# A change to a kernel

A Trainium2 kernel in raw Bass. Each change is traced through the code before it is run; then its result is given, and at the end why.

## The inputs

From the reference program:

~~~python
D_MODEL = 1024
BATCH = 1
SEQ = 256
DEPTH = 2
CHUNK = 64
WINDOW = 128
WINDOW_CHUNKS = WINDOW // CHUNK
EPS = 1e-6
NEG_INF = -1e30
N_Q_HEADS = 8
N_KV_HEADS = 2
HEAD_DIM = 64
ATTN_WIDTH = N_Q_HEADS * HEAD_DIM
KV_WIDTH = N_KV_HEADS * HEAD_DIM
GLA_HEADS = 4
GLA_WIDTH = D_MODEL - ATTN_WIDTH
GLA_HEAD_V = GLA_WIDTH // GLA_HEADS
GLA_KEY_WIDTH = GLA_WIDTH // 2
GLA_HEAD_K = GLA_KEY_WIDTH // GLA_HEADS
GATE_RANK = 16
GATE_TAU = 16.0
D_FF = 2816
IN_COLS = ATTN_WIDTH + 2 * KV_WIDTH + 2 * GLA_KEY_WIDTH + GLA_WIDTH + GATE_RANK + GLA_WIDTH
kernel_name = "hymba_swa_sink_gla_macaron"
_drawn_inputs = setup_inputs
def setup_inputs(seed: int = 0) -> dict:
    key = jax.random.key(seed)
    ks = jax.random.split(key, 24)
    nrm = lambda k, shape, scale: jax.random.normal(k, shape, jnp.float32) * scale
    gain = lambda k, shape: 1.0 + 0.02 * jax.random.normal(k, shape, jnp.float32)
    L, D, F = DEPTH, D_MODEL, D_FF
    return {
        "x": jax.random.normal(ks[0], (BATCH, SEQ, D), jnp.float32),
        "ffn1_norm": gain(ks[1], (L, D)),
        "ffn1_w_gate": nrm(ks[2], (L, D, F), D ** -0.5),
        "ffn1_w_up": nrm(ks[3], (L, D, F), D ** -0.5),
        "ffn1_w_down": nrm(ks[4], (L, F, D), F ** -0.5),
        "mix_norm": gain(ks[5], (L, D)),
        "w_in": nrm(ks[6], (L, D, IN_COLS), D ** -0.5),
        "attn_sinks": nrm(ks[7], (L, N_Q_HEADS), 0.5),
        "attn_out_norm": gain(ks[8], (L, ATTN_WIDTH)),
        "gla_gate_up": nrm(ks[9], (L, GATE_RANK, GLA_KEY_WIDTH), GATE_RANK ** -0.5),
        "gla_gate_bias": nrm(ks[10], (L, GLA_KEY_WIDTH), 0.1),
        "gla_out_norm": gain(ks[11], (L, GLA_HEAD_V)),
        "w_out": nrm(ks[12], (L, D, D), D ** -0.5),
        "ffn2_norm": gain(ks[13], (L, D)),
        "ffn2_w_gate": nrm(ks[14], (L, D, F), D ** -0.5),
        "ffn2_w_up": nrm(ks[15], (L, D, F), D ** -0.5),
        "ffn2_w_down": nrm(ks[16], (L, F, D), F ** -0.5),
        "final_norm": gain(ks[17], (D,)),
    }
def setup_inputs(seed=0):
    import zlib
    import numpy as np
    out = dict(_drawn_inputs(seed))
    spreads = {}
    factors = {'ffn1_norm': 3.634,
     'attn_out_norm': 13.384,
     'gla_gate_bias': 2.728,
     'gla_out_norm': 20.429,
     'ffn2_norm': 6.114,
     'final_norm': 8.248,
     'attn_sinks': 4.845}
    for name, (base, spread) in spreads.items():
        noise = np.random.default_rng([zlib.crc32(name.encode()), seed]).standard_normal(out[name].shape)
        drawn = base * np.exp(spread * noise) if base else spread * noise
        out[name] = __import__('jax').numpy.asarray(drawn.astype(out[name].dtype))
    for name, factor in factors.items():
        out[name] = (out[name] * factor).astype(out[name].dtype)
    return out
~~~

## The kernel

This version passes the check below. Parts that the changes do not touch are left out, as marked.

~~~python
from contextlib import ExitStack
import concourse.bass as bass
from concourse import mybir
F32 = mybir.dt.float32
F32R = mybir.dt.float32r
I32 = mybir.dt.int32
ALU = mybir.AluOpType
ACT = mybir.ActivationFunctionType
AX = mybir.AxisListType
P = 128
SEQ = 256
D = 1024
DEPTH = 2
KT = D // P
TT = SEQ // P
FF = 2816
UC = 256
GROUPS = FF // UC
FT = UC // P
CHUNK = 64
NCH = SEQ // CHUNK
HEADS = 8
HD = 64
GH = 4
DK = 64
RANK = 16
TAU = 16.0
EPS = 1e-6
SLOT = KT * UC
WIDE = UC + RANK
C_Q, C_K = 0, 512
C_QG, C_KG, C_VG, C_RG = 768, 1024, 1280, 1808
G_MIX, G_FFN2, G_NEXT = 0, KT, 2 * KT
G_ATT = 3 * KT
G_BIAS = G_ATT + 4
G_GLA = G_BIAS + 2
G_SINK = G_GLA + 1
G_UP = G_SINK + HEADS
NPAR = G_UP + 256
SEEN = 320
K_DIST, K_MASK, K_ID = 0, SEEN, SEEN + P
NCST = K_ID + P
FU = 3 * GROUPS
MU = 15
LU = 2 * FU + MU
FFN_TURN = (0, (FU + MU) // 3)
MIX_TURN = FU // 3
TURNS = LU // 3
FIRST = [(0,), (1,), (2, 3), (4, 5), (6, 7)]
LAST = len(FIRST) - 1
QUEUED = 2
WO_K = [(0,), (1,), (2, 3), (4,), (5,), (6, 7)]
WIDTH = [SLOT, KT * WIDE] + [SLOT] * 7 + [D * len(ks) for ks in WO_K]
(M_KV, M_V1, M_Q0, M_Q1, M_QG, M_KG, M_V0, M_R0, M_R1, M_WO) = range(10)
PAIRED = [M_Q0, M_Q1, M_WO, M_WO + 1, M_WO + 2]
STEP = 32
STACK = 3 * STEP
BLOCKS = ((1, 64, 192), (0, 256, 128))
ST = 1
WARM = 11
SETS = 6
KEEP = 10
ENDS = [(0, 2), (2, 4), (4, 5), (5, 6), (6, 8)]
RS = 8
MAGIC = float(0x5F3759DF)
def head(s):
    return s // 2 + 4 * (s % 2)
def trunk(nc, xt, par_d, gain0_d, cst_d, fg, fu, fd, w_in, w_out, out):
    ctx = ExitStack()
    with ctx:
        def sb(name, shape, dt=F32):
            return ctx.enter_context(nc.sbuf_tensor(name, shape, dt))
        def sem(name):
            return ctx.enter_context(nc.semaphore(name))
# ... lines 75 to 123 left out
        S = sb("S", [P, HEADS, 3 * P])
        PT = sb("PT", [P, HEADS, 3 * P])
# ... lines 126 to 128 left out
        L = sb("L", [P, HEADS, 2])
# ... lines 130 to 132 left out
        AT = sb("AT", [P, 8, P])
        Sta = sb("Sta", [P, 3, 2, P])
        sg = sb("sg", [P, 4, SEQ])
        at32 = work[:, 0:4, :]
        o_tok = work[:, 4:8, :].rearrange("p (t a) c -> p t (a c)", t=TT)
        o_sq = sq[:, 4:8, :].rearrange("p (t a) c -> p t (a c)", t=TT)
        sg_tok = sg[:, :, :].rearrange("p (t a) c -> p t (a c)", t=TT)
        def o_tile(tt, h):
            return ps[1 + h % 2][:, tt * UC + h // 2 * P:tt * UC + (h // 2 + 1) * P]
        at_parts = h_parts[:, :, :, :].rearrange("p (a b) f t -> p a (b f) t", a=2)
        mixhi = [at_parts[:, 0, k, :] for k in range(4)] + [xhi[:, k, :] for k in range(4, KT)]
        mixlo = [at_parts[:, 1, k, :] for k in range(4)] + [xlo[:, k, :] for k in range(4, KT)]
        ps = [ctx.enter_context(nc.psum_tensor(f"ps{i}", [P, 512], F32)) for i in range(8)]
        acc = [ps[4 + i][:, :].rearrange("p (m t) -> p m t", m=2) for i in range(4)]
        def tiles(bank):
            return ps[bank][:, :].rearrange("p (m t) -> p m t", m=2)
        def split_views(slot, width, halves):
            r, h, lo = raw[:, slot, 0:width], whi[:, slot, 0:width], wlo[:, slot, 0:width]
            if halves:
                r = r.rearrange("p (h n c) -> p h n c", h=2, c=HD)
                h, lo = (w.rearrange("p (n h c) -> p h n c", h=2, c=HD) for w in (h, lo))
            return r, h, lo
        ident = cst[:, K_ID:K_ID + P]
        dist = cst[:, K_DIST:K_DIST + SEEN]
        mask = cst[:, K_MASK:K_MASK + P].bitcast(I32)
# ... lines 158 to 186 left out
        ss_done = sem("ss_done")
        rs_step = sem("rs_step")
        eps_in = sem("eps_in")
        rb_ps = sem("rb_ps")
        rb_done = sem("rb_done")
        a_done, silu_done, u_done, h_done, hhi_done, hlo_done = (
# ... lines 193 to 218 left out
        def first_piece(q, u, ks, signal):
            w, c = ((fg[0], 0), (fu[0], 0), (fg[0], UC), (fu[0], UC))[u]
            q.dma_start(raw[:, u % 3, ks[0] * UC:(ks[-1] + 1) * UC].rearrange("p (k c) -> p k c", k=len(ks)),
                        w[0, ks[0] * P:(ks[-1] + 1) * P, c:c + UC].rearrange("(k p) c -> p k c", p=P)
                        ).then_inc(signal, 16)
        @block.sync
        def _(sp):
            def load(slot, turn, src, width, shape):
                sp.wait_ge(lo_done, 3 * turn + slot - 2)
                sp.sem_inc(waits_met, 1)
                dst = raw[:, slot, 0:width]
                if shape:
                    dst = dst.rearrange(*shape[0], **shape[1])
                sp.dma_start(dst, src).then_inc(loaded[slot], 16)
            by_k = (("p (k c) -> p k c",), dict(k=KT))
            by_f = (("p (k c) -> p k c",), dict(k=FT))
            def up_unit(w, l, g):
                return w[bass.ds(l, 1), :, bass.ds(g * UC, UC)].rearrange("a (k p) c -> p (a k) c", p=P)
            def down_unit(w, l, g):
                return w[bass.ds(l, 1), bass.ds(g * UC, UC), :].rearrange("a (k p) c -> p (a k) c", p=P)
            def group0(f, l, turn):
                load(0, turn, up_unit(fg[f], l, 0), SLOT, by_k)
                load(1, turn, up_unit(fu[f], l, 0), SLOT, by_k)
            def group(f, l, g, turn):
                load(2, turn + g - 1, up_unit(fg[f], l, g), SLOT, by_k)
                load(0, turn + g, up_unit(fu[f], l, g), SLOT, by_k)
                load(1, turn + g, down_unit(fd[f], l, g - 1), SLOT, by_f)
# ... lines 246 to 252 left out
            for p in range(KT // 2):
                if p + 1 < LAST:
                    sp.wait_ge(lo_piece, 3 * (p + 1) + 1)
                else:
                    sp.wait_ge(lo_done, 1)
                sp.sem_inc(waits_met, 1)
                first_piece(sp, 3, (2 * p, 2 * p + 1), s_fourth[p])
            for l in range(DEPTH):
# ... lines 261 to 267 left out
                if l:
                    sp.wait_ge(up_step, 2 * l)
                else:
                    sp.wait_ge(s_set, SETS)
                sp.sem_inc(waits_met, 1)
# ... lines 273 to 282 left out
                for i in range(MU):
# ... lines 284 to 286 left out
                    elif i in PAIRED:
                        if i in (M_Q0, M_Q1):
                            c = C_Q + (i - M_Q0) * P
                            dst = raw[:, i % 3, 0:SLOT].rearrange("p (h k c) -> p h k c", h=2, k=KT)
                            halves = [(dst[:, h], wi[:, :, c + h * 4 * HD:c + h * 4 * HD + P]) for h in range(2)]
                        else:
                            ks = WO_K[i - M_WO]
                            wo = w_out[bass.ds(l, 1), 0:512, :].rearrange("a (h j p) c -> h p (a j) c", h=2, p=HD)
                            halves = [(raw[HD * h:HD * h + HD, i % 3, 0:WIDTH[i]].rearrange(
                                "p (k c) -> p k c", k=len(ks)), wo[h, :, ks[0]:ks[-1] + 1, :]) for h in range(2)]
                        sp.wait_ge(lo_done, 3 * (tm + i // 3) + i % 3 - 2)
# ... lines 298 to 300 left out
                        continue
                    else:
                        ks = WO_K[i - M_WO]
                        shape = (("p (k c) -> p k c",), dict(k=len(ks)))
# ... lines 305 to 321 left out
        def _(pe):
            def three(o, w_hi, w_lo, x_hi, x_lo, start, stop):
                pe.matmul(o, w_hi, x_hi, start=start, stop=False, skip_group_check=True)
                pe.matmul(o, w_hi, x_lo, start=False, stop=False, skip_group_check=True)
                return pe.matmul(o, w_lo, x_hi, start=False, stop=stop, skip_group_check=True)
            def split_ready(slot, turn):
                pe.wait_ge(lo_done, 3 * turn + slot + 1)
            def weights(slot, k, per, a, n):
                return (whi[:, slot, k * per + a:k * per + a + n], wlo[:, slot, k * per + a:k * per + a + n])
            def sum_of(m, alone):
                return tiles(2)[:, 0, :] if alone and m == KT - 1 else acc[m // 2][:, m % 2, :]
            def up_tile(o, slot, ft):
                for k in range(KT):
                    w_hi, w_lo = weights(slot, k, UC, ft * P, P)
                    last = three(o, w_hi, w_lo, xhi[:, k, :], xlo[:, k, :], k == 0, k == KT - 1)
                return last
            def up(slot, turn, bank):
                split_ready(slot, turn)
                for ft in range(FT):
                    last = up_tile(tiles(bank)[:, ft, :], slot, ft)
                last.then_inc(unit_done, 1)
            def down(slot, turn, hb, first, alone=False, halves=False):
                if halves:
                    pe.wait_ge(half_split, 1)
                else:
                    split_ready(slot, turn)
                for ft in range(FT):
                    if halves and ft:
                        split_ready(slot, turn)
                    for m in range(KT):
                        w_hi, w_lo = weights(slot, ft, D, m * P, P)
                        last = three(sum_of(m, alone), w_hi, w_lo, hhi[hb][:, ft, :], hlo[hb][:, ft, :],
                                     first and ft == 0 and (m % 2 == 0 or (alone and m == KT - 1)), False)
                last.then_inc(unit_done, 1)
            def finish(slot, turn, per_k, x_hi, x_lo):
                split_ready(slot, turn)
                for m in range(KT):
                    for n, (h, lo) in enumerate(zip(x_hi, x_lo)):
                        w_hi, w_lo = weights(slot, n, per_k, m * P, P)
                        last = three(sum_of(m, False), w_hi, w_lo, h, lo, False, n == len(x_hi) - 1)
                    if m == KT - 1:
                        last.then_inc(unit_done, 1)
                    elif m % 2:
                        last.then_inc(acc_pair, 1)
            def finish_two(turn, grp):
                def add(m, slot, ft, stop=False):
                    w_hi, w_lo = weights(slot, ft, D, m * P, P)
                    return three(sum_of(m, True), w_hi, w_lo, hhi[slot - 1][:, ft, :], hlo[slot - 1][:, ft, :], False, stop)
                split_ready(1, turn)
                for m in range(KT):
                    add(m, 1, 0)
                for ms in ((0, 1), (2, 3), (4, 5), (6,), (7,)):
                    for m in ms:
                        last = add(m, 1, 1)
                    if ms[0] == 0:
                        pe.wait_ge(hlo_done, grp + GROUPS)
                        split_ready(2, turn)
                    elif ms[0] == KT - 1:
                        last.then_inc(unit_done, 1)
                    for m in ms:
                        add(m, 2, 0)
                        last = add(m, 2, 1, stop=True)
                    last.then_inc(unit_done if ms[0] == KT - 1 else acc_pair, 1)
            def square_sums(v):
                pe.wait_ge(sqsum_done, v + 1)
                for t in range(TT):
                    last = pe.matmul(ps[3][:, t:t + 1], sqsum[:, t * P:(t + 1) * P], ones[:, 0:1],
                                     start=True, stop=True, skip_group_check=True)
                last.then_inc(ss_done, 1)
            def spread(o, call, y, n):
                pe.wait_ge(rs_step, RS * (call + 1))
                for i in range(n):
                    last = pe.transpose(o[i // 4][:, i % 4 * P:(i % 4 + 1) * P], y[:, i:i + 1].to_broadcast([P, P]), ident)
                return last
            def half_rows(bank):
                for _ in range(2):
                    pe.matmul(ps[bank][:, 0:P], ident[0:HD, :], ident[0:HD, :],
                              start=True, stop=True, skip_group_check=True)
            def spread_r(call, y):
                spread([ps[3][:, 256:512]], call, y, TT).then_inc(rb_ps, 1)
            def up_pairs(bank, slot, v):
                for p in range(KT // 2):
                    for ft in range(FT):
                        for k in (2 * p, 2 * p + 1):
                            if ft == 0:
                                pe.wait_ge(xlo_done, KT * v + k + 1)
                            w_hi, w_lo = weights(slot, k, UC, ft * P, P)
                            last = three(tiles(bank)[:, ft, :], w_hi, w_lo, xhi[:, k, :], xlo[:, k, :],
                                         k == 0 and ft == 0, k == KT - 1)
                last.then_inc(unit_done, 1)
            def piece_hi(u, p, bank):
                if p < LAST:
                    pe.wait_ge(hi_piece, 3 * p + u + 1)
                else:
                    pe.wait_ge(hi_done, u + 1)
                for k in FIRST[p]:
                    for ft in range(FT):
                        pe.matmul(tiles(bank)[:, ft, :], weights(u, k, UC, ft * P, P)[0], xhi[:, k, :],
                                  start=k == 0 and ft == 0, stop=False, skip_group_check=True)
            def piece_lo(u, p, bank):
                for k in FIRST[p]:
                    pe.wait_ge(xlo_done, k + 1)
                    for ft in range(FT):
                        pe.matmul(tiles(bank)[:, ft, :], weights(u, k, UC, ft * P, P)[0], xlo[:, k, :],
                                  start=False, stop=False, skip_group_check=True)
                if p < LAST:
                    pe.wait_ge(lo_piece, 3 * p + u + 1)
                else:
                    split_ready(u, 0)
                for k in FIRST[p]:
                    for ft in range(FT):
                        last = pe.matmul(tiles(bank)[:, ft, :], weights(u, k, UC, ft * P, P)[1], xhi[:, k, :],
                                         start=False, stop=k == KT - 1, skip_group_check=True)
                if p == LAST:
                    last.then_inc(unit_done, 1)
                elif u == 0:
                    last.then_inc(first_free, 1)
            def first_units():
                for p in range(len(FIRST)):
                    piece_hi(0, p, 2)
                    if p < 2:
                        piece_hi(1, p, 7)
                    piece_lo(0, p, 2)
                    if p == LAST:
                        square_sums(0)
                    if p >= 2:
                        piece_hi(1, p, 7)
                    piece_hi(2, p, 0)
                    piece_lo(1, p, 7)
                    if p == LAST:
                        pe.wait_ge(s_cst, 16)
                        spread_r(0, rs_y)
                        half_rows(5)
                    piece_lo(2, p, 0)
                for p in range(KT // 2):
                    if p < KT // 2 - 1:
                        pe.wait_ge(lo_piece, 3 * LAST + p + 1)
                    else:
                        split_ready(0, 1)
                    for ft in range(FT):
                        for k in (2 * p, 2 * p + 1):
                            w_hi, w_lo = weights(0, k, UC, ft * P, P)
                            last = three(tiles(1)[:, ft, :], w_hi, w_lo, xhi[:, k, :], xlo[:, k, :],
                                         k == 0 and ft == 0, k == KT - 1)
                last.then_inc(unit_done, 1)
            def begin_ffn(v, t):
                split_ready(0, t)
                up_pairs(2, 0, v)
                split_ready(1, t)
                pe.wait_ge(resid_up, 4 * (v + 1))
                up_tile(tiles(7)[:, 0, :], 1, 0)
                square_sums(v)
                up_tile(tiles(7)[:, 1, :], 1, 1).then_inc(unit_done, 1)
            def ffn(f, l):
                t = l * TURNS + FFN_TURN[f]
                v = 3 * l + 2 * f
                grp = (2 * l + f) * GROUPS
                if l == 0 and f == 0:
                    first_units()
                else:
                    split_ready(2, t)
                    up_tile(tiles(0)[:, 0, :], 2, 0)
                    spread_r(5 * l + 4 * f, rs_y)
                    up_tile(tiles(0)[:, 1, :], 2, 1).then_inc(unit_done, 1)
                    up(0, t + 1, 1)
                pe.wait_ge(hlo_done, grp + 1)
                if f:
                    pe.wait_ge(resid_up, 4 * (3 * l + 3))
                else:
                    pe.wait_ge(resid_up, 4 * (3 * l + 1))
                alone = f == 1 and l == DEPTH - 1
                down(1, t + 1, 0, True, alone, l == 0 and f == 0)
                if l == 0 and f == 0:
                    half_rows(3)
                with pe.Fori(2, GROUPS - alone) as g:
                    pe.wait_ge(a_done, grp + g)
                    up(2, t + g - 1, 0)
                    pe.wait_ge(u_done, grp + g)
                    up(0, t + g, 1)
                    pe.wait_ge(hlo_done, grp + g)
                    down(1, t + g, 0, False, alone)
                if alone:
                    g = GROUPS - 1
                    pe.wait_ge(a_done, grp + g)
                    up(2, t + g - 1, 0)
                    pe.wait_ge(u_done, grp + g)
                    up(0, t + g, 1)
                    pe.wait_ge(hlo_done, grp + g)
                    finish_two(t + g, grp)
                    return
                pe.wait_ge(hlo_done, grp + GROUPS)
                finish(2, t + GROUPS - 1, D, [hhi[1][:, i, :] for i in range(FT)],
                       [hlo[1][:, i, :] for i in range(FT)])
            def project(i, t, o, between=None):
                slot, turn = i % 3, t + i // 3
                split_ready(slot, turn)
                for ft in range(FT):
                    last = up_tile(o[:, ft, :], slot, ft)
                    if ft == 0 and between:
                        between()
                last.then_inc(unit_done, 1)
            def project_tokens(i, t, outs, between=None):
                slot, turn = i % 3, t + i // 3
                split_ready(slot, turn)
                per = WIDTH[i] // KT
                for tt in range(TT):
                    for k in range(KT):
                        w_hi, w_lo = weights(slot, k, per, 0, per)
                        x = slice(tt * P, (tt + 1) * P)
                        last = three(outs[tt], xhi[:, k, x], xlo[:, k, x], w_hi, w_lo, k == 0, k == KT - 1)
                    if tt == 0 and between:
                        between()
                last.then_inc(unit_done, 1)
            def scores(s, l):
                j, b, bank = s // 2, HD * (s % 2), 4 + s % 4
                if s >= 4:
                    pe.wait_ge(S_ev, HEADS * l + s - 3)
                for t, a, n in BLOCKS:
                    last_key = (t + 1) * P
                    last = pe.matmul(ps[bank][:, a:a + n], qT[b:b + HD, j, t * P:(t + 1) * P],
                                     kv[b:b + HD, 0, last_key - n:last_key],
                                     start=True, stop=True, skip_group_check=True)
                last.then_inc(sc_ps, 1)
            def turn_probs(s, l):
                bank = 5 + s % 3
                pe.wait_ge(pn_done, HEADS * l + s + 1)
                if s < 3:
                    pe.wait_ge(S_ev, HEADS * (l + 1))
                else:
                    pe.wait_ge(pt_ev, HEADS * l + s - 2)
                for b in range(3):
                    last = pe.transpose(ps[bank][:, b * P:(b + 1) * P], S[:, s, b * P:(b + 1) * P], ident)
                last.then_inc(pt_ps, 1)
            def mix(l):
# ... lines 556 to 563 left out
                def rank_tokens():
                    pe.wait_ge(rb_done, v + 1)
                    pe.wait_ge(lr_hi, 2 * ev)
                    pe.wait_ge(lr_lo, ev)
                    for tt in range(TT):
                        last = pe.transpose(ps[3][0:STACK, tt * P:(tt + 1) * P], lr_tok[:, tt, :], ident)
                    last.then_inc(lr_ps, 1)
                project(M_Q0, t, tiles(7), rank_tokens)
                pe.wait_ge(kv_ev, ev)
                pe.wait_ge(lr_ev, ev)
                for tt in range(TT):
                    last = pe.transpose(ps[3][:, tt * P:(tt + 1) * P], kv[:, 1, tt * P:(tt + 1) * P], ident)
                last.then_inc(vt_ps, 1)
                pe.wait_ge(up_step, 2 * ev)
                for j in range(2):
                    last = pe.matmul(tiles(4)[:, j, :], up_w[:, j * P:(j + 1) * P], glr[:, :],
                                     start=True, stop=True, skip_group_check=True)
                last.then_inc(logit_ps, 1)
                project(M_Q1, t, tiles(0))
# ... lines 583 to 597 left out
                for j in range(2):
                    for tt in range(TT):
                        for h in (2 * j, 2 * j + 1):
                            b, c = DK * (h % 2), (2 * j + tt) * P
                            last = pe.matmul(ps[3 + h % 2][:, c:c + P], ke[b:b + DK, j, tt * P:(tt + 1) * P],
                                             qe[b:b + DK, j, tt * P:(tt + 1) * P],
                                             start=True, stop=True, skip_group_check=True)
                            if j == 1 and tt == TT - 1:
                                last.then_inc(A_ps, 1)
                pe.wait_ge(qg_ev, ev)
                pe.wait_ge(kend_done, ev)
                for j in range(2):
                    for tt in range(TT):
                        last = pe.transpose(ps[1][:, (2 * j + tt) * P:(2 * j + tt + 1) * P],
                                            kend[:, j, tt * P:(tt + 1) * P], ident)
                last.then_inc(ket_ps, 1)
                for s in range(HEADS):
                    turn_probs(s, l)
                for j in range(4):
                    bank = (7, 5)[j // 2]
                    pe.wait_ge(pt_ev, HEADS * l + max(2 * j + 2, (6, 7)[j // 2]))
                    for s in (2 * j, 2 * j + 1):
                        b = HD * (s % 2)
                        o = tiles(bank)[b:b + HD, j % 2, :]
                        pe.matmul(o[:, 0:P], va[:, 0, b:b + HD], PT[:, s, 2 * P:3 * P],
                                  start=True, stop=True, skip_group_check=True)
                        pe.matmul(o[:, P:2 * P], va[:, 0, b:b + HD], PT[:, s, 0:P],
                                  start=True, stop=False, skip_group_check=True)
                        last = pe.matmul(o[:, P:2 * P], va[:, 1, b:b + HD], PT[:, s, P:2 * P],
                                         start=False, stop=True, skip_group_check=True)
                    if j % 2:
                        last.then_inc(pv_ps, 1)
# ... lines 630 to 633 left out
                for c in range(3):
                    if c == 1:
                        pe.wait_ge(A_ev, 2 * ev)
                        pe.sem_inc(waits_met, 1)
                    for h in range(GH):
                        j, b, r = h // 2, DK * (h % 2), CHUNK * (c % 2)
                        o = ps[(6, 4, 6)[c]][b:b + DK, (c // 2 * 2 + j) * P:(c // 2 * 2 + j + 1) * P]
                        last = pe.matmul(o, ket[r:r + CHUNK, 2 * j + c // 2, b:b + DK],
                                         vg[r:r + CHUNK, c // 2, h * P:(h + 1) * P],
                                         start=True, stop=True, skip_group_check=True)
                last.then_inc(upd_ps, 1)
                def attention_sums():
                    pe.wait_ge(asum_done, ev)
                    for tt in range(TT):
                        last = pe.matmul(ps[3][:, tt:tt + 1], sqsum_a[:, tt * P:(tt + 1) * P], ones[:, 0:1],
                                         start=True, stop=True, skip_group_check=True)
                    last.then_inc(ass_done, 1)
                project_tokens(M_R0, t, [ps[0][:, 0:UC], ps[0][:, UC:2 * UC]], attention_sums)
                pe.wait_ge(kg_ev, ev)
                for tt in range(TT):
                    for h in range(GH):
                        pe.matmul(o_tile(tt, h), AT[:, 4 * (h % 2) + 2 * (h // 2) + tt, :], vg[:, tt, h * P:(h + 1) * P],
                                  start=tt == 0 and h < 2, stop=False, skip_group_check=True)
                spread([ps[3][:, 256:512]], 5 * l + 2, rs_y, TT).then_inc(rA_ps, 1)
                pe.wait_ge(st_done, 5 * ev)
                for c in range(1, NCH):
                    for h in range(GH):
                        j, b, r = h // 2, DK * (h % 2), CHUNK * (c % 2)
                        last = pe.matmul(o_tile(c // 2, h)[r:r + CHUNK, :], qe[b:b + DK, j, c * CHUNK:(c + 1) * CHUNK],
                                         Sta[b:b + DK, c - 1, j, :], start=False, stop=True, skip_group_check=True)
                        if c == NCH - 1 and h >= 2:
                            last.then_inc(o_ps, 1)
                pe.wait_ge(sg_done, 4 * l + 2)
                project_tokens(M_R1, t, [ps[0][:, 0:UC], ps[0][:, UC:2 * UC]])
                pe.wait_ge(at_ev, 2 * ev)
                for i in range(M_WO, MU - 1):
                    slot, turn = i % 3, t + i // 3
                    split_ready(slot, turn)
                    ks = WO_K[i - M_WO]
                    if ks[0] < 4:
                        pe.wait_ge(mlo_done, 4 * l + 1 + ks[0] // 2)
                    else:
                        pe.wait_ge(mlo_done, 4 * l + 3)
                    for n, k in enumerate(ks):
                        for m in range(KT):
                            w_hi, w_lo = weights(slot, n, D, m * P, P)
                            last = three(acc[m // 2][:, m % 2, :], w_hi, w_lo, mixhi[k], mixlo[k],
                                         k == 0 and m % 2 == 0, False)
                    last.then_inc(unit_done, 1)
                    if i == M_WO + 1:
                        pe.wait_ge(og_done, 2 * ev)
                        for h in range(GH):
                            for tt in range(TT):
                                last = pe.transpose(ps[3 * (h // 2)][:, (h % 2 * TT + tt) * P:(h % 2 * TT + tt + 1) * P],
                                                    o_tok[:, tt, h * P:(h + 1) * P], ident)
                            if h % 2:
                                last.then_inc(og_ps, 1)
                        half_rows(1)
                pe.wait_ge(mlo_done, 4 * ev)
                i, ks = MU - 1, WO_K[-1]
                finish(i % 3, t + i // 3, D, [mixhi[k] for k in ks], [mixlo[k] for k in ks])
            pe.sem_inc(unit_done, ST)
            pe.wait_ge(s_set, 1)
            for _ in range(WARM):
                pe.matmul(ps[3][:, 0:P], ones[:, :], ones[:, :], start=True, stop=True, skip_group_check=True)
            pe.wait_ge(s_set, SETS)
            for l in range(DEPTH):
                ffn(0, l)
                mix(l)
                begin_ffn(3 * l + 2, l * TURNS + FFN_TURN[1])
                ffn(1, l)
                if l < DEPTH - 1:
                    begin_ffn(3 * (l + 1), (l + 1) * TURNS)
            def column_sums(squares, first=False, last=False):
                for t in range(TT):
                    done = pe.matmul(ps[3][:, t:t + 1], squares[:, t * P:(t + 1) * P], ones[:, 0:1],
                                     start=first and t == 0, stop=last, skip_group_check=True)
                return done
            def tile_sums(m, **flags):
                pe.wait_ge(sq_done, 2 * (3 * DEPTH - 1) + m - 2)
                return column_sums(sq[:, m, :], **flags)
            tile_sums(6, first=True)
            pe.wait_ge(sqsum_done, 3 * DEPTH + 1)
            column_sums(sqsum[:, :])
            tile_sums(7, last=True).then_inc(ss_done, 1)
            for _ in range(KEEP):
                pe.transpose(ps[1][:, 0:P], ident, ident)
            spread_r(5 * DEPTH, rs_y)
            spread([ps[0]], 5 * DEPTH, rs_y, TT).then_inc(rb_ps, 1)
        @block.scalar
        def _(act):
            def split_hi(slot, turn, width=SLOT, halves=False):
                act.wait_ge(loaded[slot], 16 * (turn if slot else turn - 1))
                act.wait_ge(unit_done, ST + 3 * turn + slot - 2)
                r, h, _ = split_views(slot, width, halves)
                nc.scalar.activation(h, r, ACT.Copy).then_inc(hi_done, 1)
            def first_hi(u, p):
                act.wait_ge(s_piece[u][p], 16)
                c = slice(FIRST[p][0] * UC, (FIRST[p][-1] + 1) * UC)
                nc.scalar.activation(whi[:, u, c], raw[:, u, c], ACT.Copy
                                     ).then_inc(hi_piece if p < LAST else hi_done, 1)
            def fourth_hi(p):
                act.wait_ge(s_fourth[p], 16)
                if p + 1 < LAST:
                    act.wait_ge(first_free, p + 2)
                else:
                    act.wait_ge(unit_done, ST + 1)
                c = slice(2 * p * UC, (2 * p + 2) * UC)
                nc.scalar.activation(whi[:, 0, c], raw[:, 0, c], ACT.Copy
                                     ).then_inc(hi_piece if p < KT // 2 - 1 else hi_done, 1)
            def half_hi(ft):
                act.wait_ge(loaded[1], 16)
                act.wait_ge(unit_done, ST + 2)
                c = slice(ft * D, (ft + 1) * D)
                nc.scalar.activation(whi[:, 1, c], raw[:, 1, c], ACT.Copy).then_inc(hi_done if ft else half_up, 1)
            def gains(v, gain):
                for p in range(KT // 2):
                    act.wait_ge(resid_up, 4 * v + p + 1)
                    for m in (2 * p, 2 * p + 1):
                        nc.scalar.activation(xhi[:, m, :], resid[:, m, :], ACT.Copy,
                                             scale=gain[:, m:m + 1]).then_inc(xhi_done, 1)
            def squares():
                for half in range(2):
                    four = slice(4 * half, 4 * half + 4)
                    nc.scalar.activation(sq[:, four, :], resid[:, four, :], ACT.Square).then_inc(sq_done, 1)
            def silu(n):
                act.wait_ge(a_done, n + 1)
                nc.scalar.activation(s32[:, :, :], a32[:, :, :], ACT.Silu).then_inc(silu_done, 1)
            def h_hi(hb, n, turn=None):
                act.wait_ge(h_done, n + 1)
                if turn is not None:
                    act.wait_ge(unit_done, ST + 3 * turn + 2)
                nc.scalar.activation(hhi[hb][:, :, :], h32[:, :, :], ACT.Copy).then_inc(hhi_done, 1)
            def ffn(f, l, after):
                t = l * TURNS + FFN_TURN[f]
                grp = (2 * l + f) * GROUPS
                if l or f:
# ... lines 771 to 773 left out
                    h_hi(0, grp)
                else:
                    silu(0)
                    half_hi(0)
# ... lines 778 to 790 left out
            def mix(l):
                t = l * TURNS + MIX_TURN
                ev = l + 1
                def split_mix(i):
                    if i in PAIRED:
                        in_slot = [u for u in PAIRED if u % 3 == i % 3]
                        act.wait_ge(half_loaded[i % 3], 16 * (len(in_slot) * l + in_slot.index(i) + 1))
                    split_hi(i % 3, t + i // 3, WIDTH[i], halves=i in (M_Q0, M_Q1))
                def v_out(i, outs):
                    act.wait_ge(unit_done, ST + 3 * t + i + 1)
                    h = UC * (i == M_V1)
                    for tt in range(TT):
                        nc.scalar.activation(vg[:, tt, h:h + UC], outs[tt], ACT.Copy, scale=rcol[:, tt:tt + 1]
                                             ).then_inc(v_ev, 1)
                split_mix(2)
                squares()
                split_mix(3)
                act.wait_ge(rs_step, RS * (5 * l + 2))
                act.wait_ge(unit_done, ST + 3 * t + M_V1 + 1)
                for tt in range(TT):
# ... lines 811 to 834 left out
                def exps(half):
                    act.wait_ge(nm_done, 2 * l + half + 1)
                    for s in range(4 * half, 4 * half + 4):
                        for tt, a, n in BLOCKS:
                            e = nc.scalar.activation(S[:, s, a:a + n], S[:, s, a:a + n], ACT.Exp,
                                                     bias=nm[:, s, tt:tt + 1], accum_out=L[:, s, tt:tt + 1])
                        e.then_inc(exp_done, 1)
                    act.wait_ge(ds_done, 2 * l + half + 1)
                    nc.scalar.activation(es[:, 4 * half:4 * half + 4, :], ds[:, 4 * half:4 * half + 4, :],
                                         ACT.Exp).then_inc(es_done, 1)
                def probs_out(s):
                    act.wait_ge(pt_ps, HEADS * l + s + 1)
                    nc.scalar.copy(PT[:, s, :], ps[5 + s % 3][:, 0:3 * P]).then_inc(pt_ev, 1)
# ... lines 848 to 864 left out
                def gate_out(i):
                    act.wait_ge(unit_done, ST + 3 * t + i + 1)
                    c = UC * (i == M_R1)
                    for tt in range(TT):
                        nc.scalar.activation(sg_tok[:, tt, c:c + UC], ps[0][:, tt * UC:(tt + 1) * UC], ACT.Silu,
                                             scale=rcol[:, tt:tt + 1]).then_inc(sg_done, 1)
# ... lines 871 to 876 left out
                for p in range(2):
                    act.wait_ge(o_ps, 2 * l + p + 1)
                    for h in (p, p + 2):
                        for tt in range(TT):
                            e = nc.scalar.activation(o_sq[:, tt, h * P:(h + 1) * P], o_tile(tt, h), ACT.Square,
                                                     accum_out=osum[:, GH * tt + h:GH * tt + h + 1])
                    e.then_inc(osq_done, 1)
                gate_out(M_R1)
# ... lines 885 to 910 left out
                def to_mixer():
                    split_hi(0, t0 + MIX_TURN, WIDTH[0])
                    split_hi(1, t0 + MIX_TURN, WIDTH[1])
                    act.wait_ge(s_par, 16 * (l + 1))
                    gains(3 * l + 1, par[:, G_MIX:G_MIX + KT])
# ... lines 916 to 923 left out
                def to_next():
                    if l < DEPTH - 1:
                        split_hi(0, t0 + TURNS)
                        split_hi(1, t0 + TURNS)
                        gains(3 * l + 3, par[:, G_NEXT:G_NEXT + KT])
                        split_hi(2, t0 + TURNS)
                        squares()
                ffn(1, l, to_next)
            v = 3 * DEPTH
            def scaled(m):
                nc.scalar.activation(work[:, m, :], resid[:, m, :], ACT.Copy,
                                     scale=par[:, G_NEXT + m:G_NEXT + m + 1]).then_inc(scaled_done, 1)
            for n, ms in enumerate(((0, 1), (2, 3), (4, 5), (6,), (7,))):
# ... lines 937 to 939 left out
                for m in ((0, 1), (2, 3), (), (4,), (5, 6, 7))[n]:
                    scaled(m)
            act.wait_ge(rb_ps, v + 2)
            nc.scalar.copy(rB[:, :], ps[0][:, 0:256]).then_inc(r_copied, 1)
            for n in (2, 4):
# ... lines 945 to 948 left out
        def _(dve):
            def split_lo(slot, turn, width=SLOT, halves=False):
                dve.wait_ge(hi_done, 3 * turn + slot + 1)
                r, h, lo = split_views(slot, width, halves)
                nc.vector.tensor_tensor(lo, r, h.bitcast(F32), ALU.subtract).then_inc(lo_done, 1)
            def gain_lo(v, m, gain):
                dve.wait_ge(xhi_done, KT * v + m + 1)
                nc.vector.scalar_tensor_tensor(out=xlo[:, m, :], in0=resid[:, m, :], scalar=gain[:, m:m + 1],
                                               in1=xhi[:, m, :].bitcast(F32), op0=ALU.mult, op1=ALU.subtract
                                               ).then_inc(xlo_done, 1)
            def first_lo(u, p):
                if p < LAST:
                    dve.wait_ge(hi_piece, 3 * p + u + 1)
                else:
                    dve.wait_ge(hi_done, u + 1)
                c = slice(FIRST[p][0] * UC, (FIRST[p][-1] + 1) * UC)
                nc.vector.tensor_tensor(wlo[:, u, c], raw[:, u, c], whi[:, u, c].bitcast(F32), ALU.subtract
                                        ).then_inc(lo_piece if p < LAST else lo_done, 1)
            def fourth_lo(p):
                if p < KT // 2 - 1:
                    dve.wait_ge(hi_piece, 3 * LAST + p + 1)
                else:
                    dve.wait_ge(hi_done, 4)
                c = slice(2 * p * UC, (2 * p + 2) * UC)
                nc.vector.tensor_tensor(wlo[:, 0, c], raw[:, 0, c], whi[:, 0, c].bitcast(F32), ALU.subtract
                                        ).then_inc(lo_piece if p < KT // 2 - 1 else lo_done, 1)
            def half_lo(ft):
                if ft:
                    dve.wait_ge(hi_done, 5)
                else:
                    dve.wait_ge(half_up, 1)
                c = slice(ft * D, (ft + 1) * D)
                nc.vector.tensor_tensor(wlo[:, 1, c], raw[:, 1, c], whi[:, 1, c].bitcast(F32), ALU.subtract
                                        ).then_inc(lo_done if ft else half_split, 1)
            def residual(v, last_unit, scale, gain):
                for p in range(KT // 2):
                    if p < 3:
                        dve.wait_ge(acc_pair, 3 * (v - 1) + p + 1)
                    else:
                        dve.wait_ge(unit_done, ST + last_unit + 1)
                    x = resid[:, 2 * p:2 * p + 2, :]
# ... lines 990 to 995 left out
                gain_lo(v, KT - 1, gain)
            def rsqrt(call, s, n, count, y):
                base, a = RS * call, rs_a[:, 0:n]
                scale = 0.375 * count ** 0.5
                def then(k, ins):
                    ins.then_inc(rs_step, 1)
                    if k < RS:
                        dve.wait_ge(rs_step, base + k)
                then(1, nc.vector.tensor_scalar(y.bitcast(I32), s.bitcast(I32), -0.5, MAGIC, ALU.mult, ALU.add))
                then(2, nc.vector.tensor_tensor(a, y, y, ALU.mult))
# ... lines 1006 to 1016 left out
            def add_eps(o, x, y, count):
                return nc.vector.scalar_tensor_tensor(out=o, in0=x, scalar=EPS * count / P, in1=y,
                                                      op0=ALU.add, op1=ALU.add)
            def norm_r(v, call, y):
                dve.wait_ge(ss_done, v + 1)
                rsqrt(call, ps[3][:, 0:TT], TT, D, y[:, 0:TT])
            def flat(a, b):
                return sq[:, a:b, :].rearrange("p m t -> p (m t)")
            def sum_squares(v, steps):
                dve.wait_ge(sq_done, 2 * v)
                nc.vector.tensor_tensor(flat(0, 4), flat(0, 4), flat(4, 8), ALU.add).then_inc(sum_step, 1)
                dve.wait_ge(sum_step, steps + 1)
                nc.vector.tensor_tensor(flat(0, 2), flat(0, 2), flat(2, 4), ALU.add).then_inc(sum_step, 1)
                dve.wait_ge(sum_step, steps + 2)
                add_eps(sqsum[:, :], sq[:, 0, :], sq[:, 1, :], D).then_inc(sqsum_done, 1)
            def norm_b(v):
                dve.wait_ge(rb_ps, v + 1)
                nc.vector.tensor_copy(rB[:, :], ps[3][:, 256:512]).then_inc(rb_done, 1)
            def r_tiles(n):
                return rB[:, :].unsqueeze(1).to_broadcast([P, n, SEQ])
            def gate_out(n, unit, bank=0):
                dve.wait_ge(unit_done, ST + unit + 1)
                nc.vector.tensor_tensor(a32[:, :, :], tiles(bank), r_tiles(2), ALU.mult).then_inc(a_done, 1)
            def up_out(n, unit, bank=1):
                dve.wait_ge(unit_done, ST + unit + 1)
                nc.vector.tensor_tensor(u32[:, :, :], tiles(bank), r_tiles(2), ALU.mult).then_inc(u_done, 1)
                dve.wait_ge(u_done, n + 1)
                dve.wait_ge(silu_done, n + 1)
                nc.vector.tensor_tensor(h32[:, :, :], s32[:, :, :], u32[:, :, :], ALU.mult).then_inc(h_done, 1)
            def h_lo(hb, n):
                dve.wait_ge(hhi_done, n + 1)
                nc.vector.tensor_tensor(hlo[hb][:, :, :], h32[:, :, :], hhi[hb][:, :, :].bitcast(F32),
                                        ALU.subtract).then_inc(hlo_done, 1)
            def stacked_weights(l):
                dve.wait_ge(s_up, 48 * (l + 1))
                if l:
                    dve.wait_ge(logit_ps, l)
                nc.vector.tensor_copy(up_w[:, :], up32[:, :]).then_inc(up_step, 1)
                dve.wait_ge(up_step, 2 * l + 1)
                low = slice(2 * STEP, STACK)
                nc.vector.tensor_tensor(up_w[low, :], up32[low, :], up_w[low, :].bitcast(F32),
                                        ALU.subtract).then_inc(up_step, 1)
            def ffn(f, l, v, after):
                t = l * TURNS + FFN_TURN[f]
                grp = (2 * l + f) * GROUPS
                if l or f:
# ... lines 1063 to 1069 left out
                    h_lo(0, grp)
                else:
                    fourth_lo(0)
                    norm_r(0, 0, rs_y)
# ... lines 1074 to 1098 left out
            def mix(l):
# ... lines 1100 to 1102 left out
                def split_mix(i):
                    split_lo(i % 3, t + i // 3, WIDTH[i], halves=i in (M_Q0, M_Q1))
                def done(i):
                    dve.wait_ge(unit_done, ST + 3 * t + i + 1)
# ... lines 1107 to 1122 left out
                nc.vector.tensor_copy(glr[:, :], ps[3][0:STACK, 0:SEQ]).then_inc(lr_ev, 1)
                def q_out(half, bank):
                    nc.vector.scalar_tensor_tensor(out=qT[:, 2 * half:2 * half + 2, :], in0=tiles(bank),
                                                   scalar=HD ** -0.5, in1=r_tiles(2), op0=ALU.mult, op1=ALU.mult
                                                   ).then_inc(q_ev, 1)
                done(M_Q0)
# ... lines 1129 to 1132 left out
                def biased(s):
                    dve.wait_ge(sc_ps, HEADS * l + s + 1)
                    nc.vector.scalar_tensor_tensor(out=S[:, s, 64:384], in0=dist, scalar=2.0 ** -(head(s) + 1),
                                                   in1=ps[4 + s % 4][:, 64:384], op0=ALU.mult, op1=ALU.add
                                                   ).then_inc(S_ev, 1)
# ... lines 1138 to 1148 left out
                for j in range(2):
                    b4 = bb[:, j, :].rearrange("p (c t) -> p c t", c=NCH)
                    d = nc.vector.tensor_tensor(bd[:, j, :].rearrange("p (c t) -> p c t", c=NCH),
                                                b4[:, :, CHUNK - 1:CHUNK].to_broadcast([P, NCH, CHUNK]), b4,
                                                ALU.subtract)
                d.then_inc(bd_done, 1)
                sink = par[:, G_SINK:G_SINK + HEADS].unsqueeze(2).to_broadcast([P, HEADS, 2])
                def maxima(half):
                    h = slice(4 * half, 4 * half + 4)
# ... lines 1158 to 1201 left out
                for b in range(2):
                    dve.wait_ge(A_ps, 2 * l + b + 1)
                    dve.sem_inc(waits_met, 1)
                    nc.vector.copy_predicated(AT[:, 4 * b:4 * b + 4, :], mask.unsqueeze(1).to_broadcast([P, 4, P]),
                                              ps[3 + b][:, :].rearrange("p (a t) -> p a t", a=4)).then_inc(A_ev, 1)
                split_mix(8)
# ... lines 1208 to 1242 left out
                rsqrt(5 * l + 3, rs_v[:, :], 8, P, rs_y[:, 0:8])
                dve.wait_ge(rs_step, RS * (5 * l + 4))
                dve.wait_ge(sg_done, 4 * ev)
                for tt in range(TT):
                    for h in range(GH):
                        c = slice(h * P, (h + 1) * P)
                        e = nc.vector.scalar_tensor_tensor(out=o_tok[:, tt, c], in0=o_tile(tt, h),
                                                           scalar=rs_y[:, GH * tt + h:GH * tt + h + 1],
                                                           in1=sg_tok[:, tt, c], op0=ALU.mult, op1=ALU.mult)
# ... lines 1252 to 1293 left out
                def to_mixer():
                    split_lo(0, t0 + MIX_TURN, WIDTH[0])
                    dve.wait_ge(s_par, 16 * (l + 1))
                    residual(3 * l + 1, 3 * (t0 + MIX_TURN) - 1, 0.5, par[:, G_MIX:G_MIX + KT])
                    split_lo(1, t0 + MIX_TURN, WIDTH[1])
                def to_next():
                    if l < DEPTH - 1:
                        split_lo(0, t0 + TURNS)
                        residual(3 * l + 3, 3 * (t0 + TURNS) - 1, 0.5, par[:, G_NEXT:G_NEXT + KT])
                        split_lo(1, t0 + TURNS)
                        sum_squares(3 * l + 3, 7 * l + 8)
                        split_lo(2, t0 + TURNS)
# ... lines 1306 to 1313 left out
            v = 3 * DEPTH
            def last_residual(a, b, bank):
                x = resid[:, a:b, :]
                nc.vector.scalar_tensor_tensor(out=x, in0=tiles(bank)[:, 0:b - a, :], scalar=0.5, in1=x,
                                               op0=ALU.mult, op1=ALU.add).then_inc(resid_up, 1)
# ... lines 1319 to 1331 left out
            rsqrt(5 * DEPTH, ps[3][:, 0:TT], TT, D, rs_y[:, 0:TT])
            dve.wait_ge(rb_ps, v + 1)
            dve.wait_ge(scaled_done, KT)
            for n, (a, b) in enumerate(ENDS[:-1]):
# ... lines 1336 to 1340 left out
            def add(o, a, b):
                return nc.gpsimd.tensor_tensor(o, a, b, ALU.add)
            def flat(a, b):
                return sq[:, a:b, :].rearrange("p m t -> p (m t)")
# ... lines 1345 to 1357 left out
    def tiles(g):
        return np.ascontiguousarray(g.reshape(-1, P).T)
# ... lines 1360 to 1375 left out
    for tt, a, n in BLOCKS:
# ... lines 1377 to 1385 left out
def kernel(**inputs):
# ... lines 1387 to 1396 left out
    ap = {n: nc.dram_tensor(f"in_{n}", v.shape, F32, kind="ExternalInput").ap() for n, v in arrays.items()}
    out = nc.dram_tensor("out_x", (P, KT, SEQ), F32, kind="ExternalOutput").ap()
# ... lines 1399 to 1404 left out
~~~

## The check

Each version is built for the chip and then run in the instruction-level simulator with its race detector on. The run must end, and the outputs must be finite and agree with the reference within bounds. A version can fail by a data race, a semaphore race, a deadlock, NaN or inf, wrong values, a read of memory that it has not written, or a refusal by the build. The simulator fills memory that was never written with NaN and refuses most reads of bytes that still belong to an earlier tile. The race detector takes semaphore waits and drains, with what follows from them, as order. Queue order serves between TensorE's matmuls and transposes, except in the row-tile case below; on another engine it does not order a compute instruction's write after an earlier compute instruction's read, whatever the distance. It also counts as data races, when nothing orders them, two engines on one PSUM bank and 32-partition quadrant, reads included; two matmuls from different row tiles of one tiling mode into one bank and quadrant; and two Pool instructions in which different Q7 cores both read or both write the same 16 partitions, the cores being counted from each operand's start partition. A wait on an engine's compute instruction covers its earlier compute instructions. Most reads of SBUF or PSUM bytes last written under another tensor's name are refused, padding included.

## Change 1, to the kernel above

~~~diff
--- before.py
+++ after.py
@@ -393,12 +393,15 @@
                 for i in range(n):
                     last = pe.transpose(o[i // 4][:, i % 4 * P:(i % 4 + 1) * P], y[:, i:i + 1].to_broadcast([P, P]), ident)
                 return last
-            def half_rows(bank):
-                for _ in range(2):
-                    pe.matmul(ps[bank][:, 0:P], ident[0:HD, :], ident[0:HD, :],
-                              start=True, stop=True, skip_group_check=True)
+            def by_halves(o, x):
+                for a in (HD, 0):
+                    last = pe.transpose(o[:, a:a + HD], x[a:a + HD, :], ident[a:a + HD, a:a + HD])
+                return last
             def spread_r(call, y):
-                spread([ps[3][:, 256:512]], call, y, TT).then_inc(rb_ps, 1)
+                pe.wait_ge(rs_step, RS * (call + 1))
+                for i in range(TT):
+                    last = by_halves(ps[3][:, (TT + i) * P:(TT + i + 1) * P], y[:, i:i + 1].to_broadcast([P, P]))
+                last.then_inc(rb_ps, 1)
             def up_pairs(bank, slot, v):
                 for p in range(KT // 2):
                     for ft in range(FT):
@@ -451,7 +454,6 @@
                     if p == LAST:
                         pe.wait_ge(s_cst, 16)
                         spread_r(0, rs_y)
-                        half_rows(5)
                     piece_lo(2, p, 0)
                 for p in range(KT // 2):
                     if p < KT // 2 - 1:
@@ -491,8 +493,6 @@
                     pe.wait_ge(resid_up, 4 * (3 * l + 1))
                 alone = f == 1 and l == DEPTH - 1
                 down(1, t + 1, 0, True, alone, l == 0 and f == 0)
-                if l == 0 and f == 0:
-                    half_rows(3)
                 with pe.Fori(2, GROUPS - alone) as g:
                     pe.wait_ge(a_done, grp + g)
                     up(2, t + g - 1, 0)
@@ -684,11 +684,14 @@
                         pe.wait_ge(og_done, 2 * ev)
                         for h in range(GH):
                             for tt in range(TT):
-                                last = pe.transpose(ps[3 * (h // 2)][:, (h % 2 * TT + tt) * P:(h % 2 * TT + tt + 1) * P],
-                                                    o_tok[:, tt, h * P:(h + 1) * P], ident)
+                                o = ps[3 * (h // 2)][:, (h % 2 * TT + tt) * P:(h % 2 * TT + tt + 1) * P]
+                                x = o_tok[:, tt, h * P:(h + 1) * P]
+                                if h == GH - 1 and tt == TT - 1:
+                                    last = by_halves(o, x)
+                                else:
+                                    last = pe.transpose(o, x, ident)
                             if h % 2:
                                 last.then_inc(og_ps, 1)
-                        half_rows(1)
                 pe.wait_ge(mlo_done, 4 * ev)
                 i, ks = MU - 1, WO_K[-1]
                 finish(i % 3, t + i // 3, D, [mixhi[k] for k in ks], [mixlo[k] for k in ks])
~~~

### Trace

1. The hunks, in order.
- Hunk 1 removes `half_rows(bank)`. It adds `by_halves(o, x)`, two `pe.transpose` calls for `a` in (64, 0). It also rewrites `spread_r`: the same `rs_step` wait, then four half transposes into `ps[3][:, 256:512]`, and one `rb_ps` increment.
- Hunk 2 removes `half_rows(5)` from `first_units`.
- Hunk 3 removes `half_rows(3)` after the first `down` of layer 0.
- Hunk 4 splits the last of the eight `o_tok` transposes (h = 3, tt = 1) by halves into bank 3, columns 384 to 512, and removes `half_rows(1)`. `og_ps` still rises on odd h.

2. Shapes and values of `by_halves`. With a = 64 the input is `x[64:128, :]`, [64, 128], the identity is `ident[64:128, 64:128]`, [64, 64], and the output is `o[:, 64:128]`, [128, 64]. A transpose is `in.T @ identity`, so K = 64, M = 128 and N = 64, and output column 64 + c takes partition 64 + c of x. With a = 0 the other 64 columns are filled. Is the block of the identity right? `ident[a:a+HD, a:a+HD]` is a diagonal block, hence a 64 by 64 identity, and both operands start at partition a. Together the halves give exactly the old 128 by 128 transpose, so the values do not change.

3. Operand legality. All tensors here are F32 and the bank is F32, so a transpose keeps its dtype. Row starts are 0 and 64, outputs start at partition 0, and each output of 64 columns lies inside one 2 KiB bank. The source `y[:, i:i + 1].to_broadcast([P, P])` is sliced to 64 partitions with its zero step kept; the old code fed the same broadcast whole. No refusal follows from these shapes.

4. Indices in `spread_r`. TT = 2, so i = 0 writes columns (2 + 0) * 128 = 256 to 384 and i = 1 writes 384 to 512. The old call passed `ps[3][:, 256:512]` with i = 0, 1, which are the same columns. `norm_b` reads `ps[3][:, 256:512]` after `rb_ps`; all four blocks are written before that increment, so no column is left unwritten.

5. Waits and counts. `pe.wait_ge(rs_step, RS * (call + 1))` moved from `spread` into `spread_r` unchanged. For call 0 it is 8, for call 10 (after the layers) it is 88. The following `spread([ps[0]], ...)` keeps its own wait. `rb_ps` rises once per call, as before, and the increment sits on the last instruction, the half with a = 0.

6. Do the two halves keep an order that serves? The a = 64 instruction uses array rows 64 to 127; the a = 0 instruction uses rows 0 to 63. Both have K = 64 and M = 128, hence one tiling mode (64 rows by 128 columns) and two different row tiles. Both write partitions 0 to 127, all four quadrants, of `ps[3]`. The Trainium skill's PSUM page states that different row tiles may not access one PSUM bank at the same time, that the ISA does not prevent it, and that software must synchronise them; two such writes into one bank and quadrant raise the collision error. The columns being disjoint does not help, because the rule goes by bank and quadrant.

7. Is anything between them that orders them? In `by_halves` the loop body is one `pe.transpose`, with no increment and no wait. The only increment, `last.then_inc(rb_ps, 1)`, comes after the fourth. So the sequence is row tile 64, row tile 0, row tile 64, row tile 0, all into bank 3 with no semaphore between. The TensorE page does say that matmuls start and complete in program order, but the check does not grant queue order to two matmuls from different row tiles of one tiling mode into one bank and quadrant, and counts this pair as a data race by name.

8. How does code that the diff leaves alone deal with the same situation? `scores` uses `b = HD * (s % 2)` with bank `4 + s % 4`, so parity 0 goes to banks 4 and 6 and parity 1 to 5 and 7. The A products use bank `3 + h % 2` with `b = DK * (h % 2)`. The state updates use `(6, 4, 6)[c]` with rows `64 * (c % 2)`. Each holds one row tile per bank within its group. `by_halves` is the place where that separation breaks, which agrees with step 6.

9. The removed `half_rows` calls. Each wrote bank 5, 3 or 1 twice from row tile 0 alone, with no increment. Does a reader need those bytes? Bank 5 columns 0 to 128 are then part of `acc[1]`, and `down(..., first=True)` starts it with `start` at even m, overwriting. For bank 3, `square_sums` rewrites columns 0 and 1 with `start=True` before a later norm. Bank 1 is rewritten by the next up unit with `start` at k = 0. No wait went away with the calls, so these removals close without a fault.

10. The mixer site. For h = 3, tt = 1 the bank is `ps[3 * (3 // 2)]` = `ps[3]` and the columns are (1 * 2 + 1) * 128 = 384 to 512. The halves again come from row tiles 64 and 0 into one bank with nothing between. The preceding three transposes of that bank are full 128 rows, a different mode. `og_ps` for h = 3 follows the last half, so readers stay covered. This site repeats the fault of step 7, later in the run.

11. When is it first met? `ffn(0, 0)` calls `first_units`, which at p == LAST waits for `s_cst` and runs `spread_r(0, rs_y)`. That is the first FFN of layer 0, reached on every schedule, before any output exists. The waits there (`s_cst` 16, `rs_step` 8) are met as before, so nothing hangs earlier.

12. Weighing. Values, counts, shapes and coverage close in steps 2 to 5 and 9. What remains is the pair of half transposes from row tiles 64 and 0 into bank 3, all quadrants, unordered, first in `spread_r(0, rs_y)` and again at h = 3, tt = 1. The forecast is a data race reported on PSUM bank 3 at the first `spread_r`.

Verdict before the run: it fails with a data race (chance of passing: 6 in 100).

### Result

The version failed with a data race.

~~~text
PsumBankConflict: PSUM bank conflict (core 0): PE WRITE(ps3) and the earlier PE WRITE(ps3) both use PSUM bank 3, partitions 0-31, and nothing orders them: the earlier instruction is PE instruction #150 and engine PE is only synchronized with PE instructions through #133. PSUM collision: two Tensor Engine matmuls from different row tiles (stationary operands at SBUF partitions 64 and 0, tiling mode 64x128) write the same PSUM bank quadrant (partitions 0-127 and 0-127) without ordering. The PE array runs different row tiles of one tiling mode concurrently; on trn2 this is NRT error 1004 (PSUM_COLLISION) at 4 or more fp32 columns per matmul and silently wrong sums at 1-2 columns.
Prior Instruction I-621 :  PE Matmult wait:S[rs_step]>=8 out=[dt.float32@ps3_set+320:[[512, 128], [1, 64]]] in=[dt.float32@cst_set+37376:[[576, 64], [1, 64]], dt.float32@rs_y_set+512:[[8, 64], [0, 128]]] start_tensor_calc=True stop_tensor_calc=True is_transpose=True tile_size=(64, 128) tile_position=(64, 0) 
Current Instruction I-622 :  PE Matmult out=[dt.float32@ps3_set+256:[[512, 128], [1, 64]]] in=[dt.float32@cst_set+448:[[576, 64], [1, 64]], dt.float32@rs_y_set:[[8, 64], [0, 128]]] start_tensor_calc=True stop_tensor_calc=True is_transpose=True tile_size=(64, 128) tile_position=(0, 0) 
~~~

## Trying a fix

Step 7 found this fault: I-621 (#150, row tile 64) and I-622 (row tile 0) are the first two halves that `by_halves` writes into bank 3, in mode 64x128. Step 10's mixer site has the same slip. Here a PE semaphore wait or an explicit drain is needed where the row tile changes between these halves, which share bank 3.

~~~diff
--- before.py
+++ after.py
@@ -189,4 +189,5 @@
         eps_in = sem("eps_in")
         rb_ps = sem("rb_ps")
+        upper_done = sem("upper_done")
         rb_done = sem("rb_done")
         a_done, silu_done, u_done, h_done, hhi_done, hlo_done = (
@@ -394,13 +395,18 @@
                     last = pe.transpose(o[i // 4][:, i % 4 * P:(i % 4 + 1) * P], y[:, i:i + 1].to_broadcast([P, P]), ident)
                 return last
-            def by_halves(o, x):
+            upper_calls = []
+            def by_halves(pairs):
                 for a in (HD, 0):
-                    last = pe.transpose(o[:, a:a + HD], x[a:a + HD, :], ident[a:a + HD, a:a + HD])
+                    for o, x in pairs:
+                        last = pe.transpose(o[:, a:a + HD], x[a:a + HD, :], ident[a:a + HD, a:a + HD])
+                    if a:
+                        upper_calls.append(a)
+                        last.then_inc(upper_done, 1)
+                        pe.wait_ge(upper_done, len(upper_calls))
                 return last
             def spread_r(call, y):
                 pe.wait_ge(rs_step, RS * (call + 1))
-                for i in range(TT):
-                    last = by_halves(ps[3][:, (TT + i) * P:(TT + i + 1) * P], y[:, i:i + 1].to_broadcast([P, P]))
-                last.then_inc(rb_ps, 1)
+                by_halves([(ps[3][:, (TT + i) * P:(TT + i + 1) * P], y[:, i:i + 1].to_broadcast([P, P]))
+                           for i in range(TT)]).then_inc(rb_ps, 1)
             def up_pairs(bank, slot, v):
                 for p in range(KT // 2):
@@ -688,5 +694,5 @@
                                 x = o_tok[:, tt, h * P:(h + 1) * P]
                                 if h == GH - 1 and tt == TT - 1:
-                                    last = by_halves(o, x)
+                                    last = by_halves([(o, x)])
                                 else:
                                     last = pe.transpose(o, x, ident)
~~~

Both upper halves now run first, and one wait on the last of them orders every lower half behind them. The mixer pair gets the same wait, and `rb_ps` and `og_ps` stay on the last lower half. Each call adds one increment outside `Fori`, so the Python count matches and later increments follow the wait. The risks are one more semaphore and a conflict at the new 64-row writes against left-out lines; later PE waits, such as on `rb_done`, likely cover those. Chance of passing: 88 in 100.

The patched version passed the check.

The run confirms that the patched order satisfies the check at both sites, though not each hunk apart, and the patched version was not run on a chip. The patch cures the fault: the half transposes and the removal of `half_rows` stay. It gives up the overlap of the two row tiles and adds one semaphore. The forecast's "likely cover those" guessed at left-out lines. No other printed place needs mending.

## Why change 1 failed

Two row tiles of one tiling mode may not write one PSUM bank and quadrant unless a wait or a drain orders them, and disjoint columns do not help. The rule is on the Trainium skill's PSUM page. Before the change each of these transposes used all 128 rows, and `half_rows` used row tile 0 alone.

A run on a chip is likely to be harmed too. That page measures an error for such matmuls at 4 or more fp32 columns, and each half has 64; a transpose here is a matmul in transpose mode.

The trace in hindsight. Steps 6 and 7 decided it, and they hold. Steps 10 and 11 hold too: the second site has the same pair, and the first `spread_r` is where the run met it. The run also settles step 3, since the build accepted the half transposes.

The failing run stopped before the second site. The patched version passes with a wait at both. Step 9's view of later users of banks 3 and 1 covers stretches of `mix` that are partly left out; the patched version keeps those removals and passes.

To carry over. When TensorE transposes or matmuls run from different row tiles of one tiling mode, as the two 64-row halves of one transpose split along its contraction rows do here, check that no two of them write one PSUM bank and quadrant without a semaphore wait or a drain that orders them, even at disjoint columns.
